# A change to a kernel

A Trainium2 kernel in Tile. Each change is traced through the code before it is run; then its result is given, and at the end why.

## The inputs

From the reference program:

~~~python
D_MODEL = 1024
BATCH = 1
SEQ = 512
DEPTH = 2
HEAD_DIM = 64
ROT_DIM = HEAD_DIM // 4
ROPE_THETA = 500000.0
NORM_EPS = 1e-6
NEG_INF = -1e30
Q_BLOCK = 128
NSA_HEADS = 8
NSA_GROUPS = 2
NSA_HPG = NSA_HEADS // NSA_GROUPS
CMP_LEN = 32
CMP_STRIDE = 16
CMP_HIDDEN = 256
SLC_LEN = 64
SLC_TOPN = 8
WINDOW = 256
SB_HEADS = 8
GLA_HEADS = 4
GLA_DK = 64
GLA_DV = 128
GLA_RANK = 16
GLA_TAU = 16.0
GLA_CHUNK = 64
FOX_HEADS = 8
BRANCH_WIDTH = 512
N_BRANCH = 4
D_FF = 4 * D_MODEL
NSA_QW = NSA_HEADS * HEAD_DIM
NSA_KVW = NSA_GROUPS * HEAD_DIM
SB_W = SB_HEADS * HEAD_DIM
FOX_W = FOX_HEADS * HEAD_DIM
SPLITS = (NSA_QW, NSA_KVW, NSA_KVW, NSA_KVW, NSA_KVW, NSA_KVW, NSA_KVW, NSA_HEADS * 3,
          SB_W, SB_W, SB_W,
          GLA_HEADS * GLA_DK, GLA_HEADS * GLA_DK, GLA_HEADS * GLA_DV, GLA_RANK, GLA_HEADS * GLA_DV,
          FOX_W, FOX_W, FOX_W, FOX_HEADS,
          N_BRANCH * D_MODEL)
D_IN = sum(SPLITS)
kernel_name = 'hybrid_nsa_sb_gla_fox_block'
def setup_inputs(seed: int = 0) -> dict:
    key = jax.random.key(seed)
    ks = jax.random.split(key, 21)
    L = DEPTH
    def nrm(k, shape, scale):
        return jax.random.normal(k, shape, jnp.float32) * scale
    x = nrm(ks[0], (BATCH, SEQ, D_MODEL), 1.0)
    offset = jax.random.randint(ks[1], (BATCH, 1), 0, 4096, dtype=jnp.int32)
    positions = jnp.arange(SEQ, dtype=jnp.int32)[None, :] + offset
    return {
        'x': x,
        'positions': positions,
        'norm_mix': 1.0 + nrm(ks[2], (L, D_MODEL), 0.02),
        'w_in': nrm(ks[3], (L, D_MODEL, D_IN), D_MODEL ** -0.5),
        'b_gate': nrm(ks[4], (L, N_BRANCH * D_MODEL), 0.02),
        'nsa_cmp_pos_k': nrm(ks[5], (L, CMP_LEN, HEAD_DIM), 0.1),
        'nsa_cmp_pos_v': nrm(ks[6], (L, CMP_LEN, HEAD_DIM), 0.1),
        'nsa_cmp_wk1': nrm(ks[7], (L, CMP_LEN * HEAD_DIM, CMP_HIDDEN), (CMP_LEN * HEAD_DIM) ** -0.5),
        'nsa_cmp_wk2': nrm(ks[8], (L, CMP_HIDDEN, HEAD_DIM), CMP_HIDDEN ** -0.5),
        'nsa_cmp_wv1': nrm(ks[9], (L, CMP_LEN * HEAD_DIM, CMP_HIDDEN), (CMP_LEN * HEAD_DIM) ** -0.5),
        'nsa_cmp_wv2': nrm(ks[10], (L, CMP_HIDDEN, HEAD_DIM), CMP_HIDDEN ** -0.5),
        'gla_w_alpha': nrm(ks[11], (L, GLA_RANK, GLA_HEADS * GLA_DK), GLA_RANK ** -0.5),
        'gla_b_alpha': nrm(ks[12], (L, GLA_HEADS * GLA_DK), 0.1),
        'gla_norm': 1.0 + nrm(ks[13], (L, GLA_DV), 0.02),
        'fox_b_f': 2.0 + nrm(ks[14], (L, FOX_HEADS), 0.1),
        'w_branch': nrm(ks[15], (L, N_BRANCH, BRANCH_WIDTH, D_MODEL), BRANCH_WIDTH ** -0.5),
        'w_out': nrm(ks[16], (L, D_MODEL, D_MODEL), D_MODEL ** -0.5),
        'norm_ff': 1.0 + nrm(ks[17], (L, D_MODEL), 0.02),
        'w_ff1': nrm(ks[18], (L, D_MODEL, D_FF), D_MODEL ** -0.5),
        'w_ff2': nrm(ks[19], (L, D_FF, D_MODEL), D_FF ** -0.5),
        'norm_final': 1.0 + nrm(ks[20], (D_MODEL,), 0.02),
    }
def setup_inputs(seed=0):
    import zlib
    import numpy as np
    out = dict(_drawn_inputs(seed))
    spreads = {}
    factors = {'b_gate': 8.0,
     'nsa_cmp_pos_k': 38.438,
     'nsa_cmp_pos_v': 2.834,
     'gla_b_alpha': 3.258,
     'gla_norm': 6.758,
     'fox_b_f': 20.978,
     'norm_final': 8.802,
     'norm_ff': 3.177}
    for name, (base, spread) in spreads.items():
        noise = np.random.default_rng([zlib.crc32(name.encode()), seed]).standard_normal(out[name].shape)
        drawn = base * np.exp(spread * noise) if base else spread * noise
        out[name] = jnp.asarray(drawn.astype(out[name].dtype))
    for name, factor in factors.items():
        out[name] = (out[name] * factor).astype(out[name].dtype)
    return out
~~~

## The kernel

This version passes the check below. Parts that the changes do not touch are left out, as marked.

~~~python
import sys
import numpy as np
import concourse.bass as bass
import concourse.tile as tile
from concourse import mybir
F32 = mybir.dt.float32
F32R = mybir.dt.float32r
I32 = mybir.dt.int32
BF16 = mybir.dt.bfloat16
AF = mybir.ActivationFunctionType
OP = mybir.AluOpType
AX = mybir.AxisListType.X
PSUM = bass.MemoryType.PSUM
DRAM = bass.MemoryType.DRAM
P = 128
S = 512
D = 1024
KT = 8
EPS = 1e-6
NEG = -1.0e30
MAGIC = 12582912.0
TWO_PI_A = 6.28125
TWO_PI_B = 0.001934051513671875
TWO_PI_C = 1.2556659646e-06
HPI = 1.5707963267948966
PI = 3.1415925
LN_SET = "natural_log_exp_and_others"
C_GMIX, C_GFF, C_BG, C_BA, C_GN, C_BF, C_PEK, C_PEV = 0, 8, 16, 48, 50, 51, 52, 68
C_GF = 84
NSMALL = 92
K_ID, K_INV, K_NI, K_ONE = 0, 128, 129, 137
K_U, K_MC, K_MF, K_B2 = 0, 128, 256, 384
NCONST = 137 + 128
GLA_LEVELS = (64, 32, 16, 8, 4, 2)
def fb(ap):
    return ap.bitcast(F32)
class Dual:
    def __init__(self, f, r):
        self._f, self._r, self.live = f, r, True
    @property
    def f(self):
        assert self.live
        return self._f
    def __getitem__(self, i):
        assert self.live
        return self._r[i]
class Kern:
    def __init__(self, tc, A, out, depth, dbg=None):
        self.tc, self.nc, self.A, self.out, self.depth = tc, tc.nc, A, out, depth
        self.dbg = dbg or {}
        self.pools = []
        self.trace = None
        self.dma_low = False
        self.cidx = 0
    TAGS = dict(wh=(2, 1024), yh=(5, 512), gt=(2, 512), v2=(4, 512), v3=(4, 768), A=(5, 512), Q1=(3, 512),
                Q2=(2, 512), m=(2, 512), r=(3, 512), p=(4, 512), sh=(3, 512), sm=(5, 64), sx=(6, 16), ng=(4,
                32), bc=(6, 1), rb=(1, 512), rt=(1, 4), hid=(1, 256), qk=(3, 512), G=(2, 512))
    def t(self, tag, cols=512, dt=F32, parts=P):
        bufs, mx = self.TAGS[tag]
        assert cols <= mx
        self.n = getattr(self, "n", 0) + 1
        return self.sb.tile([parts, cols], dt, name=f"{tag}_{self.n}", tag=tag, bufs=bufs)
    DUAL = dict(wr=(3, 1024), yl=(6, 512), e=(6, 512))
    def duals(self):
        nc = self.nc
        total = sum(n * c * 4 for n, c in self.DUAL.values())
        base = (nc.sbuf_base + 31) // 32 * 32
        self.arena = nc.alloc_sbuf_tensor("arena", [P, total // 4], F32)
        self.ring = {}
        for tag, (n, c) in self.DUAL.items():
            bufs = []
            for i in range(n):
                f = nc.alloc_sbuf_tensor_at(f"{tag}{i}f", [P, c], F32, offset=base)
                r = nc.alloc_sbuf_tensor_at(f"{tag}{i}r", [P, c], F32R, offset=base)
                bufs.append([f, r, None])
                base += c * 4
            self.ring[tag] = [0, bufs]
    def tr(self, tag):
        return self.dual(tag) if tag in self.DUAL else self.t(tag, 512, F32R)
    def dual(self, tag):
        r = self.ring[tag]
        b = r[1][r[0] % len(r[1])]
        r[0] += 1
        if b[2] is not None:
            b[2].live = False
        b[2] = Dual(b[0], b[1])
        return b[2]
    def ps(self, tag, cols=512):
        self.n = getattr(self, "n", 0) + 1
        return self.pp.tile([P, cols], F32, name=f"p{tag}_{self.n}", tag="ps" + tag,
                            bufs=self.BANKS[tag])
    def const(self, name, shape, dt=F32):
        return self.cp.tile(shape, dt, name=name, bufs=1)
    def mm(self, o, l, r, start, stop=True):
        i = self.nc.tensor.matmul(o, l, r, start=start, stop=stop, skip_group_check=True)
        if self.trace is not None:
            f = sys._getframe(1)
            b = f.f_back
            self.trace[i.ins.name] = f"{f.f_code.co_name}:{f.f_lineno}<{b.f_code.co_name}:{b.f_lineno} c{self.cidx}"
    def debug(self, name, ap, part=None):
        if name in self.dbg:
            dst = self.dbg[name]
            self.nc.sync.dma_start(dst if part is None else dst[part], ap)
    BANKS = dict(d=2, s=6)
    HI = 2000
    def hi(self):
        return self.tc.high_priority(self.HI)
    def build(self):
        tc = self.tc
        self.duals()
        with tc.tile_pool(name="cp", bufs=1) as cp, tc.tile_pool(name="sb", bufs=1) as sb, \
                tc.tile_pool(name="pp", bufs=1, space=PSUM) as pp, \
                tc.tile_pool(name="dr", bufs=1, space=DRAM) as dr:
            self.cp, self.sb, self.pp, self.dr = cp, sb, pp, dr
            self.xs = dr.tile([P, KT, S], F32, name="xs")
            with self.tc.high_priority(5000):
                self.load_small(0)
            with self.tc.high_priority(3000):
                x = self.load_x(self.A["x"])
            self.setup()
            for l in range(self.depth):
                x = self.layer(l, x)
            self.final(x)
    def load_x(self, src):
        x = []
        for k in range(KT):
            xk = self.sb.tile([P, S], F32, name=f"x{k}", tag=f"mx{k}", bufs=1)
            self.nc.sync.dma_start(xk[:], src[:, k, :])
            x.append(xk)
        return x
    def load_small(self, l):
        self.small = self.sb.tile([P, NSMALL], F32, name="small", tag="small", bufs=1)
        self.nc.sync.dma_start(self.small[:], self.A["small"][l])
    def setup(self):
        nc, A = self.nc, self.A
# ... lines 136 to 146 left out
    def setup_more(self):
        nc, A, cst = self.nc, self.A, self.cst
# ... lines 149 to 151 left out
        nc.vector.tensor_copy(maskc[:], cs2[:, K_MC:K_MC + P])
        nc.vector.tensor_copy(maskf[:], cs2[:, K_MF:K_MF + P])
        self.maskc, self.maskf = maskc[:], maskf[:]
        U8 = mybir.dt.uint8
        mask2 = self.const("mask2", [P, P], U8)
        nc.vector.tensor_copy(mask2[:], cs2[:, K_B2:K_B2 + P])
        self.mask2 = mask2[:]
        ng = 64 + 256 * (len(GLA_LEVELS) - 1)
        self.gm = self.const("gm", [P, ng], U8)
        for c0 in (0, 704):
            st = self.t("v3", 704, I32)
            n = min(704, ng - c0)
            nc.sync.dma_start(st[:, 0:n], A["gm"][:, c0:c0 + n])
            nc.vector.tensor_copy(self.gm[:, c0:c0 + n], st[:, 0:n])
        self.cmpno = self.const("cmpno", [P, S], U8)
        self.rmask = self.const("rmask", [P, S], U8)
        for d, n in ((self.cmpno, "cmp"), (self.rmask, "rmask")):
            st = self.t("r", S, I32)
            nc.sync.dma_start(st[:], A[n])
            nc.vector.tensor_copy(d[:], st[:])
        self.B = []
        for i in range(4):
            b = self.const(f"B{i}", [P, S], F32R)
            nc.gpsimd.memset(fb(b[:]), 0.0)
            if i < 2:
                nc.gpsimd.memset(fb(b[64:96, :]), -1.0)
            else:
                nc.gpsimd.memset(fb(b[96:128, :]), -1.0)
            self.B.append(b)
        self.KC, self.VC = [], []
        for i in range(2):
            v = self.const(f"VC{i}", [P, P])
            k = self.const(f"KC{i}", [P, 192])
            nc.gpsimd.memset(v[:], 0.0)
            nc.gpsimd.memset(k[:], 0.0)
            self.VC.append(v)
            self.KC.append(k)
        posi = self.t("m", S, I32)
        nc.sync.dma_start(posi[:], A["pos"][0:1, :].to_broadcast([P, S]))
        ang = self.t("p")
        nc.vector.tensor_copy(ang[:], posi[:])
        nc.vector.tensor_scalar(ang[:], ang[:], cst[:, K_INV:K_INV + 1], None, OP.mult)
        n = self.t("p")
        nc.vector.tensor_scalar(n[:], ang[:], 1.0 / (2 * np.pi), MAGIC, OP.mult, OP.add)
        nc.vector.tensor_scalar(n[:], n[:], -MAGIC, None, OP.add)
        for c in (TWO_PI_A, TWO_PI_B, TWO_PI_C):
            nc.vector.scalar_tensor_tensor(ang[:], n[:], -c, ang[:], OP.mult, OP.add)
        nc.vector.tensor_scalar(ang[:], ang[:], -PI, PI, OP.max, OP.min)
        self.Sn = self.const("Sn", [P, S])
        self.Cn = self.const("Cn", [P, S])
        nc.scalar.activation(self.Sn[:], ang[:], AF.Sin)
        nc.scalar.activation(n[:], ang[:], AF.Abs)
        nc.vector.tensor_scalar(n[:], n[:], -1.0, HPI, OP.mult, OP.add)
        last = nc.scalar.activation(self.Cn[:], n[:], AF.Sin)
        self.Sc = self.const("Sc", [P, 32])
        self.Cc = self.const("Cc", [P, 32])
        for d, s in ((self.Sc, self.Sn), (self.Cc, self.Cn)):
            nc.vector.memset(d[:], 0.0)
            nc.vector.tensor_copy(d[:, 0:31], s[:, 31:S:16])
        self.back_to_exp(last)
    def back_to_exp(self, last):
        with self.tc.high_priority():
            ld = self.nc.scalar.preload_act_table_set(LN_SET)
        self.order(last, ld)
    def order(self, a, b):
        self.tc.add_manual_dep(b.ins, a.ins.name,
                               mybir.DependencyInfo(mybir.DependencyClass.NoSync, mybir.DependencyReason.DATA),
                               reason="table order")
    def sp(self, l, c, n=1, rows=slice(0, P)):
        return self.small[rows, c:c + n]
    def chunk(self, split=True, dma_low=False):
        nc = self.nc
        i = self.cidx
        self.cidx += 1
        with self.tc.high_priority(4000 if i == 0 else 2000):
            raw = self.dual("wr")
            nc.sync.dma_start(raw.f[:], self.A["w"][i])
            if not split:
                return raw.f[:]
            wh = self.t("wh", 1024, F32R)
            nc.scalar.activation(wh[:], raw.f[:], AF.Copy)
            if dma_low:
                nc.scalar.activation(raw[:], fb(wh[:]), AF.Copy, scale=-1.0)
                nc.gpsimd.dma_start(raw[:], self.A["w"][i].bitcast(F32R), accum_op=OP.add)
            else:
                nc.vector.tensor_sub(raw[:], raw.f[:], fb(wh[:]))
        return wh, raw
    def mtile(self, xh, xl):
        wh, wl = self.chunk(dma_low=self.dma_low)
        o = self.ps(self.dtag)
        n = len(xh)
        for k in range(n):
            s = slice(k * P, (k + 1) * P)
            self.mm(o[:], wh[:, s], xh[k][:], k == 0, False)
            self.mm(o[:], wl[:, s], xh[k][:], False, False)
            self.mm(o[:], wh[:, s], xl[k][:], False, k == n - 1)
        return o
    def mhalves(self, xh, xl):
        wh, wl = self.chunk(dma_low=self.dma_low)
        for h in range(2):
            t = slice(h * 256, h * 256 + 256)
            o = self.ps(self.dtag, 256)
            for k in range(KT):
                s = slice(k * P, (k + 1) * P)
                self.mm(o[:], wh[:, s], xh[k][:, t], k == 0, False)
                self.mm(o[:], wl[:, s], xh[k][:, t], False, False)
                self.mm(o[:], wh[:, s], xl[k][:, t], False, k == KT - 1)
            yield o, t
    def vproducts(self, bank):
        acc = [self.ps(bank) for _ in range(2)]
        for half in range(2):
            wh, wl = self.chunk()
            for k in range(4):
                for t in range(4):
                    o = acc[t // 2][:, (t % 2) * 256:(t % 2) * 256 + 256]
                    kk = half * 4 + k
                    s = slice(k * 256, (k + 1) * 256)
                    ts = slice(t * P, (t + 1) * P)
                    self.mm(o, self.hh[kk][:, ts], wh[:, s], kk == 0 and t % 2 == 0, False)
                    self.mm(o, self.hl[kk][:, ts], wh[:, s], False, False)
                    self.mm(o, self.hh[kk][:, ts], wl[:, s], False, kk == 7)
        return acc
    def vtiles(self, evac, acc=None):
        acc = acc or self.vproducts("d")
        with self.hi():
            for t in range(4):
                evac(t, acc[t // 2][:, (t % 2) * 256:(t % 2) * 256 + 256])
    def rms(self, x, bank, early, in_psum=False):
        nc = self.nc
        acc = self.t("m")
        add = nc.vector.tensor_add if early else nc.gpsimd.tensor_add
        for k in range(KT):
            if k == 0:
                nc.scalar.activation(acc[:], x[k][:], AF.Square)
            else:
                sq = self.t("p")
                nc.scalar.activation(sq[:], x[k][:], AF.Square)
                add(acc[:], acc[:], sq[:])
        ss = self.ps(bank)
        for t in range(4):
            self.mm(ss[:, t:t + 1], acc[:, t * P:(t + 1) * P], self.ones[:, 0:1], t == 0)
        r = self.t("rt", 4)
        nc.vector.tensor_scalar(r[:], ss[:, 0:4], 1.0 / D, EPS, OP.mult, OP.add)
        nc.gpsimd.tensor_tensor(r[:], r[:], self.mhalf[:], OP.pow)
        dg = self.t("m")
        nc.vector.tensor_tensor(dg[:].rearrange("p (a b) -> p a b", a=4),
                                self.ident.unsqueeze(1).to_broadcast([P, 4, P]),
                                r[:].unsqueeze(2).to_broadcast([P, 4, P]), OP.mult)
        pb = self.ps(bank)
        self.mm(pb[:], self.ones, dg[:], True)
        if in_psum:
            return pb, r
        rb = self.t("rb")
        nc.scalar.activation(rb[:], pb[:], AF.Copy)
        return rb, r
    def hsplit(self, k):
        hh = self.sb.tile([P, S], F32R, name=f"hh{k}", tag=f"hh{k}", bufs=1)
        hl = self.sb.tile([P, S], F32R, name=f"hl{k}", tag=f"hl{k}", bufs=1)
        return hh, hl
    def norm_split(self, x, gcol):
        nc = self.nc
        HH, HL = [], []
        for k in range(KT):
            hh, hl = self.hsplit(k)
            g = gcol[:, k:k + 1]
            nc.scalar.activation(hh[:], x[k][:], AF.Copy, scale=g)
            nc.vector.scalar_tensor_tensor(hl[:], x[k][:], g, fb(hh[:]), OP.mult, OP.subtract)
            HH.append(hh)
            HL.append(hl)
        return HH, HL
    def scaled(self, dst, o, scale=1.0):
        with self.hi():
            self.nc.vector.scalar_tensor_tensor(dst, o, scale, self.rb[0:o.shape[0], :], OP.mult, OP.mult)
    def final(self, x):
        nc = self.nc
        g = self.sp(self.l, C_GF, 8)
        acc = self.t("m")
        for k in range(KT - 1):
            sq = acc if k == 0 else self.t("p")
            nc.scalar.activation(sq[:], x[k][:], AF.Square)
            if k > 0:
                nc.vector.tensor_add(acc[:], acc[:], sq[:])
            nc.scalar.activation(x[k][:], x[k][:], AF.Copy, scale=g[:, k:k + 1])
        k = KT - 1
        for h in range(2):
            H = slice(h * 256, h * 256 + 256)
            with self.hi():
# ... lines 339 to 342 left out
                for t in range(2):
                    self.mm(ss[:, 256 + t:257 + t], sq[:, t * P:(t + 1) * P], self.ones[:, 0:1], t == 0)
                nc.scalar.activation(x[k][:, H], x[k][:, H], AF.Copy, scale=g[:, k:k + 1])
                r = self.t("rt", 2)
                nc.vector.tensor_scalar(r[:], ss[:, 256:258], 1.0 / D, EPS, OP.mult, OP.add)
                nc.gpsimd.tensor_tensor(r[:], r[:], self.mhalf[:, 0:2], OP.pow)
                dg = self.t("r", 256)
                nc.vector.tensor_tensor(dg[:].rearrange("p (a b) -> p a b", a=2),
                                        self.ident.unsqueeze(1).to_broadcast([P, 2, P]),
                                        r[:].unsqueeze(2).to_broadcast([P, 2, P]), OP.mult)
                rb = ss[:, 0:256]
                self.mm(rb, self.ones, dg[:], True)
            for k2 in range(4):
                o = self.t("p")
                for b in range(2):
                    nc.vector.tensor_mul(o[:, b * 256:b * 256 + 256], x[2 * k2 + b][:, H], rb)
                nc.sync.dma_start(self.out[:, 2 * k2:2 * k2 + 2, H], o[:].rearrange("p (a b) -> p a b", a=2))
    def layer(self, l, x):
        nc = self.nc
        self.l = l
        if l > 0:
            self.load_small(l)
        self.hh, self.hl = self.norm_split(x, self.sp(l, C_GMIX, 8))
        p0 = self.tc.cur_priority
        acc = [self.vproducts("s") for _ in range(2)]
        with self.tc.high_priority(self.tc.cur_priority - p0):
            self.rb, self.rt = self.rms(x, "d", l == 0)
        if l == 0:
            self.setup_more()
        else:
            for k in range(KT):
                nc.sync.dma_start(self.xs[:, k, :], x[k][:])
        for c in range(2):
            self.sb_v(c, acc[c])
        self.dtag = "d"
        self.mixed, self.begun = None, set()
        self.y, self.Ab, self.st, self.cd, self.gg, self.V = {}, [None] * 4, {}, {}, {}, {}
        gens = {}
        for it in MIXERS:
            f = getattr(self, it[0])
            if it[0] in STEPS:
                g = gens.get(it[:-1])
                if g is None:
                    g = gens[it[:-1]] = f(*it[1:-1])
                next(g, None)
            else:
                f(*it[1:])
        assert all(next(g, self) is self for g in gens.values())
        self.dtag = "s"
        rtags = ["yh"] * 5 + ["yl"] * 6 + ["e"] * 5
        rtags2 = ["v3"] * 4 + ["v2"] * 4 + ["A"] * 5 + ["sh"] * 3
        HH, HL = [], []
        for k in range(KT):
            hh, hl = self.tr(rtags2[k]), self.tr(rtags2[k + 8])
            nc.scalar.activation(hh[:], self.mixed[k][:], AF.Copy)
            nc.vector.tensor_sub(hl[:], self.mixed[k][:], fb(hh[:]))
            HH.append(hh)
            HL.append(hl)
        x = self.load_x(self.A["x"] if l == 0 else self.xs)
        for m in range(KT):
            o = self.mtile(HH, HL)
            nc.vector.tensor_add(x[m][:], x[m][:], o[:])
        self.hh, self.hl = self.norm_split(x, self.sp(l, C_GFF, 8))
        self.rb, self.rt = self.rms(x, "d", False)
        for g in range(4):
            tags = rtags if g % 2 == 0 else rtags2
            RH, RL = [], []
            for m in range(8):
                o = self.mtile(self.hh, self.hl)
                r = self.t("p")
                with self.hi():
                    nc.vector.scalar_tensor_tensor(r[:], o[:], 0.0, self.rb[:], OP.max, OP.mult)
                nc.scalar.activation(r[:], r[:], AF.Square)
                rh, rl = self.tr(tags[2 * m]), self.tr(tags[2 * m + 1])
                nc.scalar.activation(rh[:], r[:], AF.Copy)
                nc.vector.tensor_sub(rl[:], r[:], fb(rh[:]))
                RH.append(rh)
                RL.append(rl)
            self.dma_low = True
            for m in range(KT):
                last = l == self.depth - 1 and g == 3 and m == KT - 1
                for o, h in self.mhalves(RH, RL) if last else ((self.mtile(RH, RL), slice(0, S)),):
                    nc.vector.tensor_add(x[m][:, h], x[m][:, h], o[:])
            self.dma_low = False
        return x
    def ysplit(self, y):
        nc = self.nc
        yh = self.t("yh", 512, F32R)
        nc.scalar.activation(yh[:], y.f[:], AF.Copy)
        nc.vector.tensor_sub(y[:], y.f[:], fb(yh[:]))
        return yh, y
    def sigmoid(self, z):
        nc = self.nc
        nc.scalar.activation(z, z, AF.Exp, scale=-1.0)
        nc.scalar.activation(z, z, AF.Ln, bias=1.0)
        nc.scalar.activation(z, z, AF.Exp, scale=-1.0)
    def branch(self, n, qt):
        nc = self.nc
        yh, yl = [a for a, _ in self.y[n]], [b for _, b in self.y[n]]
        if qt == 0:
            for i in range(4):
                self.debug(f"y{n}", fb(yh[i][:]), i)
        if self.mixed is None:
            self.mixed = [self.sb.tile([P, S], F32, name=f"mixed{k}", tag=f"mx{k}", bufs=1) for k in range(KT)]
        gt = []
        for i in range(2):
            m = qt * 2 + i
            o = self.mtile(self.hh, self.hl)
            g = self.t("gt")
            self.scaled(g[:], o[:])
            nc.vector.tensor_scalar(g[:], g[:], self.sp(self.l, C_BG + n * 8 + m), -44.0, OP.add, OP.max)
            self.sigmoid(g[:])
            gt.append(g)
        wh, wl = self.chunk()
        new = qt not in self.begun
        self.begun.add(qt)
        for j in range(2):
            m = qt * 2 + j
            o = self.ps("d")
            for k in range(4):
                s = slice(k * 256 + j * P, k * 256 + j * P + P)
                self.mm(o[:], wh[:, s], yh[k][:], k == 0, False)
                self.mm(o[:], wl[:, s], yh[k][:], False, False)
                self.mm(o[:], wh[:, s], yl[k][:], False, k == 3)
            g = gt[j][:]
            with self.hi():
                nc.vector.tensor_mul(self.mixed[m][:] if new else g, o[:], g)
            if not new:
                nc.gpsimd.tensor_add(self.mixed[m][:], self.mixed[m][:], g)
    def qk_pair(self, b_tiles=None):
        nc = self.nc
        q32, k32 = self.t("qk"), self.t("qk")
        self.scaled(q32[:], self.mtile(self.hh, self.hl)[:], 0.125)
        self.scaled(k32[:], self.mtile(self.hh, self.hl)[:])
        out = []
        for b in range(2):
            rr, ro = slice(b * 64, b * 64 + 64), slice(64 - b * 64, 128 - b * 64)
            A, Q1, Q2 = (self.t(x, 512, F32R) for x in ("A", "Q1", "Q2"))
            self.kstack(k32[rr, :], A, None if b_tiles is None else b_tiles[b], b)
            nc.scalar.activation(Q1[rr, :], q32[rr, :], AF.Copy)
            nc.vector.tensor_copy(Q1[ro, :], q32[rr, :])
            d = rr if b_tiles is None else slice(0, 64)
            nc.vector.tensor_sub(Q2[d, :], q32[rr, :], fb(Q1[rr, :]))
            out.append((A, Q1, Q2))
        return out
    def kstack(self, k, A, B, b):
        nc = self.nc
        rr, ro = slice(b * 64, b * 64 + 64), slice(64 - b * 64, 128 - b * 64)
        nc.scalar.activation(A[rr, :], k, AF.Copy)
        nc.vector.tensor_sub(A[ro, :], k, fb(A[rr, :]))
        if B is not None:
            nc.vector.tensor_copy(B[0:64, :], k)
    def regions(self, S3, win):
        w0 = 384 if win else 512
        return [(S3[0][:, 0:w0], 0), (S3[1][:, 0:384], P), (S3[2][:, 0:256], 256), (S3[2][:, 256:512], 256)]
    def pass1(self, A, Q1, win=False):
        S3 = [self.ps("s") for _ in range(3)]
        for j, (o, q0) in enumerate(self.regions(S3, win)):
            self.mm(o, A[:, j * P:(j + 1) * P], Q1[:, q0:q0 + o.shape[1]], j < 3)
        return S3
    def pass2(self, S3, B, Q2, kr, win=False):
        for j, (o, q0) in enumerate(self.regions(S3, win)):
            self.mm(o, B[kr, j * P:(j + 1) * P], Q2[kr, q0:q0 + o.shape[1]], False)
    def rowmax(self, S3, dst, win, negc=None):
        nc = self.nc
        M = self.t("m")
        dg = [S3[0][:, 0:P], S3[1][:, 0:P], S3[2][:, 0:P], S3[2][:, 384:512]]
        for j in range(4):
# ... lines 511 to 513 left out
            else:
                nc.vector.scalar_tensor_tensor(ms, dg[j], negc[j], self.maskc, OP.add, OP.add)
        if win:
            F = self.t("r", 256)
# ... lines 518 to 523 left out
        for j, (o, q0) in enumerate(offs):
# ... lines 525 to 527 left out
            else:
                nc.vector.scalar_tensor_tensor(ms, o, negc[j], ms, OP.add, OP.max)
        R = self.t("sx", 16)
        nc.vector.tensor_reduce(R[:], M[:].rearrange("p (a b) -> p a b", b=32), axis=AX, op=OP.max, apply_transpose=True)
        R4 = self.t("sm", 64, parts=32)
        r4 = R4[:].rearrange("p (a b) -> p a b", b=4)
        for i in range(4):
            nc.gpsimd.tensor_copy(r4[:, :, i], R[32 * i:32 * i + 32, :])
        m = self.t("sx", 16, parts=32)
        nc.vector.tensor_reduce(m[:], r4, axis=AX, op=OP.max)
# ... lines 538 to 540 left out
    def probs(self, S3, win=False, bias=None, strict=False):
# ... lines 542 to 547 left out
        for j, (s, q0, tl) in enumerate(srcs):
# ... lines 549 to 551 left out
            nc.scalar.activation(d, s, AF.Exp, **kw)
            nc.gpsimd.affine_select(d[:, 0:P], d[:, 0:P], [[1, P]], OP.is_gt if strict else OP.is_ge, 0.0,
                                    base=0, channel_multiplier=-1)
            if win and j < 2:
                nc.gpsimd.affine_select(d[:, 256:384], d[:, 256:384], [[-1, P]], OP.is_gt, 0.0,
                                        base=0, channel_multiplier=1)
            out.append((d, q0))
        return out
    def pv(self, o, V, pr, start=True):
        for j, (p, q0) in enumerate(pr):
            self.mm(o[:, q0:q0 + p.shape[1]], V[j], p, j == 0 and start)
    def recip(self, s, rows):
        nc = self.nc
        r = self.t("r")
        nc.scalar.activation(r[rows, :], s, AF.Ln)
        nc.scalar.activation(r[rows, :], r[rows, :], AF.Exp, scale=-1.0)
        return r
    def v_plain(self, tag, c):
        if c == 0:
            self.V[tag] = [self.t(tag, 512) for _ in range(4)]
        V, nc = self.V[tag], self.nc
        self.vtiles(lambda t, o: nc.scalar.activation(V[t][:, c * 256:c * 256 + 256], o, AF.Copy,
                                                      scale=self.rt[:, t:t + 1]))
    def sb_v(self, c, acc):
        nc = self.nc
        if c == 0:
            self.vsb = {}
        def ev(t, o):
            v = self.sb.tile([P, S], F32R, name=f"vs{t}{c}", tag=f"mx{2 * t + c}", bufs=1)
            v4 = v[:].rearrange("p (h b) -> p h b", h=4)
            o4 = o.rearrange("p (h b) -> p h b", h=4)
            r = self.rt[:, t:t + 1]
            nc.scalar.activation(v4[:, :, 0:64], o4, AF.Copy, scale=r)
            nc.vector.scalar_tensor_tensor(v4[:, :, 64:128], o4, r, fb(v4[:, :, 0:64]), OP.mult, OP.subtract)
            self.vsb[t, c] = v
        self.vtiles(ev, acc)
    def sb_qk(self, i):
        self.st[1, i] = self.qk_pair()
    def sb_att(self, i):
        nc, st = self.nc, self.st[1, i]
        y = self.dual("yl")
        W = (512, 512, 256)
        for b in range(2):
# ... lines 595 to 598 left out
            E = [self.dual("e") for _ in range(3)]
# ... lines 600 to 606 left out
            F = [e.f for e in E]
            for n in range(3):
                e, s = F[n][:, 0:W[n]], S3[n][:, 0:W[n]]
                nc.scalar.activation(e, s, AF.Abs)
                nc.scalar.activation(e, e, AF.Exp, scale=-1.0)
                nc.scalar.activation(e, e, AF.Ln, bias=1.0)
                nc.vector.scalar_tensor_tensor(e, s, 0.0, e, OP.max, OP.add)
            yield
            def strict():
                for q in (3, 2, 0, 1):
                    d = at(F, q)[:, q * P:(q + 1) * P]
                    nc.gpsimd.affine_select(d, d, [[-1, P]], OP.is_gt, 0.0, base=0, channel_multiplier=1)
            strict()
            for q in (3, 2, 0, 1):
                c = at(F, q)[:, ::-1]
                nc.vector.tensor_tensor_scan(c, self.ones[:, 0:1].to_broadcast([P, (q + 1) * P]), c, 0.0, OP.mult, OP.add)
            for n in range(3):
                e = F[n][:, 0:W[n]]
# ... lines 625 to 634 left out
            H = []
            for n in range(3):
                hh = self.t("sh", 512, F32R)
                nc.scalar.activation(hh[:, 0:W[n]], S3[n][:, 0:W[n]], AF.Copy)
                nc.vector.tensor_sub(E[n][:, 0:W[n]], S3[n][:, 0:W[n]], fb(hh[:, 0:W[n]]))
                H.append(hh)
            yield
# ... lines 642 to 647 left out
            r = self.t("r")
            nc.scalar.activation(r[rr, :], o[64:128, :], AF.Copy)
            nc.vector.tensor_add(y.f[rr, :], o[0:64, :], r[rr, :])
            if b == 0:
                yield
        self.y.setdefault(1, []).append(self.ysplit(y))
    def vpair_evac(self, V, pair0):
        nc = self.nc
        def ev(t, o):
            v = V[t][:, pair0 * 192:(pair0 + 2) * 192].rearrange("p (a b) -> p a b", b=192)
            s = o.rearrange("p (a b) -> p a b", b=128)
            nc.scalar.activation(v[:, :, 0:64], s[:, :, 0:64], AF.Copy, scale=self.rt[:, t:t + 1])
            nc.scalar.activation(v[:, :, 128:192], s[:, :, 64:128], AF.Copy, scale=self.rt[:, t:t + 1])
            nc.gpsimd.memset(v[:, :, 64:128], 1.0)
        return ev
    def fox_v(self, c):
        if c == 0:
            self.vfox = [self.t("v3", 768) for _ in range(4)]
        self.vtiles(self.vpair_evac(self.vfox, 2 * c))
    def small_proj(self):
        nc = self.nc
        o = self.mtile(self.hh, self.hl)
        self.smallp = self.sb.tile([P, S], F32, name="smallp", tag="smallp", bufs=1)
        self.scaled(self.smallp[:], o[:])
        R = slice(64, 72)
        z = self.smallp[R, :]
        nc.vector.tensor_scalar(z, z, self.sp(self.l, C_BF, 1, R), None, OP.add)
        e = self.t("m")
        self.logsig(z, e[R, :])
        c = self.t("m")
        nc.vector.tensor_tensor_scan(c[R, :], self.ones[R, 0:1].to_broadcast([8, S]), e[R, :], 0.0, OP.mult, OP.add)
        pc = self.ps("s")
        for j in range(4):
# ... lines 681 to 686 left out
        self.gd = self.dr.tile([24, S], F32, name="gd", tag="gd", bufs=2)
        nc.sync.dma_start(self.gd[:], g)
    def fox_qk(self, i):
        self.st[3, i] = self.qk_pair(self.B)
    def fox(self, i):
# ... lines 692 to 709 left out
        self.y.setdefault(3, []).append(self.ysplit(y))
    def rope(self, o, scale, r=None):
        nc = self.nc
        x = self.t("qk")
        r = x if r is None else r
        self.scaled(x[:], o[:], scale)
        s = self.t("qk")
        nc.vector.stream_shuffle(s[:], x[:], list(range(8, 16)) + list(range(0, 8)) + list(range(16, 32)))
        nc.gpsimd.tensor_mul(s[:], s[:], self.Sn[:])
        nc.vector.tensor_mul(r[:], x[:], self.Cn[:])
        nc.vector.tensor_add(r[:], r[:], s[:])
        return r
    def compress_in(self, pecol):
# ... lines 723 to 726 left out
        for hf in range(2):
# ... lines 728 to 733 left out
            for g in range(2):
                nc.gpsimd.tensor_copy(d[:, :, g * 32 + 31], self.sp(self.l, pecol + hf * 8, 8))
            out.append(d)
        return out
    def cmp_in(self, i):
        if i == 0:
            self.load_wsm(0)
            self.hid = self.t("hid", 256)
        self.cd[i] = self.compress_in((C_PEK, C_PEV)[i])
    def cmp_step(self, i, c):
        nc, d = self.nc, self.cd[i]
        w = self.chunk(False).rearrange("p (l m) -> p l m", l=4)
        o = self.ps("d", 128)
        hv = o[:].rearrange("p (t c) -> p t c", t=2)
# ... lines 748 to 757 left out
        if c == 3:
            for t in range(2):
                ht = self.hid[:, i * 128 + t * 64:i * 128 + t * 64 + 64]
                bc = self.t("bc", 1)
                nc.vector.tensor_copy(bc[:], ht[:, 31:32])
                nc.vector.tensor_scalar(ht, ht, bc[:], None, OP.add)
    def load_wsm(self, i):
        self.wsm = self.sb.tile([P, 256], F32, name=f"wsm{i}", tag="wsm", bufs=1)
        self.nc.sync.dma_start(self.wsm[:], self.A["wsm"][self.l, i])
    def nsa_k(self, i):
        kr = self.rope(self.mtile(self.hh, self.hl), 1.0)
        for g in range(2):
            A = self.t("A", 512, F32R)
            self.kstack(kr[g * 64:g * 64 + 64, :], A, self.B[2 * i + g], g)
            self.Ab[2 * i + g] = A
    def nsa_v(self):
        self.vnsa = [self.t("v2", 512) for _ in range(4)]
        self.vtiles(self.vpair_evac(self.vnsa, 0))
    def nsa_q(self, i):
        if i == 0:
            self.q, self.yn = [], [None] * 4
        self.q.append(self.rope(self.mtile(self.hh, self.hl), 0.125, self.dual("e").f))
    def cmp_out(self):
        nc, hid = self.nc, self.hid
        u = self.t("m", 256)
        nc.scalar.activation(u[:], hid[:], AF.Square)
        nc.vector.tensor_scalar(u[:], u[:], 0.044715, 1.0, OP.mult, OP.add)
        nc.vector.tensor_mul(u[:], u[:], hid[:])
        nc.vector.tensor_scalar(u[:], u[:], 1.5957691216057308, -44.0, OP.mult, OP.max)
# ... lines 787 to 795 left out
        kx = self.t("sm", 64)
        nc.scalar.activation(kx[:], kp[:], AF.Copy)
        ksh = self.t("sm", 64)
        nc.vector.stream_shuffle(ksh[:], kx[:], list(range(8, 16)) + list(range(0, 8)) + list(range(16, 32)))
# ... lines 800 to 805 left out
        for t in range(2):
            for g in range(2):
                nc.gpsimd.tensor_copy(hr5[:, t, g], g4[:, 1, t, g * 32:g * 32 + 32].unsqueeze(1).to_broadcast([P, 4, 32]))
        for g in range(2):
            K = self.KC[g]
# ... lines 811 to 819 left out
    def gate_rows(self, pi, br):
        gb = self.t("G")
        for b in range(2):
            r = (2 * pi + b) * 3 + br
            self.nc.sync.dma_start(gb[b * 64:b * 64 + 64, :], self.gd[r:r + 1, :].to_broadcast([64, S]))
        return gb
    def nsa(self, pi):
        nc = self.nc
        g, q, Ab, V = pi // 2, self.q, self.Ab, self.vnsa
        if True:
            G = [self.gate_rows(pi, 1 + br) for br in range(2)]
            add = self.yn[pi] is not None
            y = self.yn[pi] = self.yn[pi] or self.dual("yl")
            for b in range(2):
# ... lines 834 to 836 left out
                Q1, Q2 = self.t("Q1", 512, F32R), self.t("Q2", 512, F32R)
                nc.scalar.activation(Q1[rr, :], qx, AF.Copy)
                nc.vector.tensor_copy(Q1[ro, :], qx)
                nc.vector.tensor_sub(Q2[0:64, :], qx, fb(Q1[rr, :]))
                for br in range(2):
                    win = br == 1
# ... lines 843 to 850 left out
                    r = self.recip(o[slice(64 - g * 64, 128 - g * 64), :], rr)
                    nc.gpsimd.tensor_mul(r[rr, :], r[rr, :], G[br][rr, :])
                    if br == 0 and not add:
                        nc.vector.tensor_mul(y.f[rr, :], o[od, :], r[rr, :])
                    else:
                        nc.vector.tensor_mul(r[rr, :], o[od, :], r[rr, :])
                        nc.gpsimd.tensor_add(y.f[rr, :], y.f[rr, :], r[rr, :])
                    if not (b and br):
                        yield
        if add:
            self.nsa_done(pi)
    def nsa_done(self, pi):
        self.y.setdefault(0, [None] * 4)[pi] = self.ysplit(self.yn[pi])
    def nsa_cmp(self, g):
        nc, q = self.nc, self.q
        sc = self.ps("s")
        self.mm(sc[:], self.KC[g][:, 64:192], q[2 * g][:], True, False)
        self.mm(sc[:], self.KC[g][:, 0:128], q[2 * g + 1][:], False, True)
        T = self.t("m")
        nc.vector.transpose(T[:], sc[:])
        T3 = T[:].rearrange("p (a b) -> p a b", b=32)
        nc.vector.scalar_tensor_tensor(T[:], self.cmpno[:], NEG, T[:], OP.mult, OP.add)
        mx = self.t("sx", 16)
        nc.vector.tensor_reduce(mx[:], T3, axis=AX, op=OP.max)
# ... lines 875 to 877 left out
        sm = self.t("sx", 16)
        nc.vector.tensor_reduce(sm[:], T3, axis=AX, op=OP.add)
        nc.vector.tensor_scalar(sm[:], sm[:], 0.5, None, OP.max)
        nc.vector.reciprocal(sm[:], sm[:])
# ... lines 882 to 884 left out
        for pi in (2 * g, 2 * g + 1):
            yield
            G = self.gate_rows(pi, 0)
            oc = self.ps("s")
            pr = slice(64 * (pi % 2), 64 * (pi % 2) + 64)
            self.mm(oc[:], self.VC[g][pr, :], Pc[pr, :], True)
            y = self.yn[pi]
            if y is None:
# ... lines 893 to 898 left out
    def gla_v(self, c):
        self.v_plain("v3", c)
        self.vgla = self.V["v3"]
    def gla_x(self, n, i):
        if n == 0 and i == 0:
            self.gq, self.gk, self.gb = [], [], []
        o = self.mtile(self.hh, self.hl)
        x = self.dual("e").f
        self.scaled(x[:], o[:], 1.0 if n else 0.125)
        (self.gk if n else self.gq).append(x)
    def gla_b(self, i):
        nc, l, b = self.nc, self.l, self.gb
        if i == 0:
            self.load_wsm(1)
        if True:
            o = self.ps("s")
            self.mm(o[:], self.wsm[32:48, i * P:(i + 1) * P], self.smallp[32:48, :], True)
            z = self.t("m")
            nc.vector.tensor_scalar(z[:], o[:], self.sp(l, C_BA + i), None, OP.add)
            self.logsig(z[:], z[:])
            nc.vector.tensor_scalar(z[:], z[:], 1.0 / 16.0, -80.0, OP.mult, OP.max)
            bb = self.t("qk")
            nc.vector.tensor_tensor_scan(bb[:], self.rmask[:], z[:], 0.0, OP.mult, OP.add)
            b.append(bb)
    def gla_gate(self, j):
        nc = self.nc
        o = self.mtile(self.hh, self.hl)
        g = self.t("sh")
        self.scaled(g[:], o[:])
        u = self.t("m")
        self.logsig(g[:], u[:])
        nc.scalar.activation(u[:], u[:], AF.Exp)
        nc.gpsimd.tensor_mul(g[:], g[:], u[:])
        self.gg[j] = g
    def gla(self, i):
# ... lines 934 to 937 left out
        if True:
            QZ = [self.t("G") for _ in range(2)]
            for z in QZ:
                nc.gpsimd.memset(z[:], 0.0)
            b3 = c64(b[i][:])
            tot = self.t("sx", 8)
            nc.vector.tensor_copy(tot[:], b3[:, :, 63])
            F = self.t("sx", 16)
# ... lines 946 to 977 left out
            for rr in hr:
                a, c = self.ps("s"), self.ps("s")
                self.mm(a[:, 0:P], w1[rr, 0:P], w1[rr, P:256], True)
                self.mm(a[:, P:384], w2[rr, 0:P], w2[rr, 256:512], False)
                self.mm(c[:, 0:256], w2[rr, P:256], w2[rr, 256:512], True)
                self.mm(c[:, 256:384], w1[rr, 256:384], w1[rr, 384:512], False)
                oa, oc = self.t("A", 384), self.t("A", 384)
                nc.scalar.activation(oa[:], a[:, 0:384], AF.Copy)
                nc.scalar.activation(oc[:], c[:, 0:384], AF.Copy)
                offd.append((oa, oc))
            yield
# ... lines 989 to 992 left out
            nc.scalar.activation(qe[:], d[:], AF.Exp)
            nc.scalar.activation(ke[:], d[:], AF.Exp, scale=-1.0)
            nc.vector.tensor_mul(qe[:], qe[:], q[i][:])
            nc.vector.tensor_mul(ke[:], ke[:], k[i][:])
# ... lines 997 to 1005 left out
            for li, hf in enumerate(GLA_LEVELS):
# ... lines 1007 to 1010 left out
                if hf == 64:
                    kt = k64
                    for hh, rr in enumerate(hr):
                        nc.scalar.activation(qz[rr, hh * 256:hh * 256 + 256].rearrange("p (n t) -> p n t", t=64),
                                             v4(q64[:])[rr, :, 1, :], AF.Copy)
                else:
                    e = self.t("p")
# ... lines 1018 to 1041 left out
            for hh in range(2):
# ... lines 1043 to 1046 left out
                o = self.ps("s")
                self.mm(o[:, P:512], V[0][:, vs], oa[:], True)
                self.mm(o[:, 0:P], V[0][:, vs], at[:, 0:P], False)
                self.mm(o[:, P:256], V[1][:, vs], at[:, P:256], False)
# ... lines 1051 to 1056 left out
                ss = self.ps("s")
                self.mm(ss[:], self.ones, sq[:], True)
                r = self.t("r")
                nc.scalar.activation(r[:], ss[:], AF.Ln, bias=self.eps[:], scale=1.0 / P)
                nc.scalar.activation(r[:], r[:], AF.Exp, scale=-0.5)
                y = self.dual("e")
                nc.vector.tensor_mul(y.f[:], o[:], r[:])
                nc.vector.scalar_tensor_tensor(y.f[:], y.f[:], self.sp(l, C_GN), gate[hh][:], OP.mult, OP.mult)
                ys.append(self.ysplit(y))
    def logsig(self, z, out):
        nc = self.nc
        e = self.t("r")
        r = e[z.start_partition():z.start_partition() + z.shape[0], :]
        nc.scalar.activation(r, z, AF.Abs)
        nc.scalar.activation(r, r, AF.Exp, scale=-1.0)
        nc.scalar.activation(r, r, AF.Ln, bias=1.0)
        nc.vector.scalar_tensor_tensor(out, z, 0.0, r, OP.min, OP.subtract)
def _kxm(w, c0):
    k = w.shape[0] // P
    return w[:, c0:c0 + P].reshape(k, P, P).transpose(1, 0, 2).reshape(P, k * P)
def _cols(w, cols):
    z = np.zeros((w.shape[0], P), w.dtype)
    for dst, src, n in cols:
        z[:, dst:dst + n] = w[:, src:src + n]
    return z
STEPS = dict(sb_att=8, fox=4, nsa=8, nsa_cmp=3, gla=11)
MIXERS = [tuple(int(a) if a.isdigit() else a for a in w.split(".")) for w in """
# ... lines 1084 to 1097 left out
branch.2.1 branch.2.0 branch.2.2 branch.2.3
""".split()]
def weight_stream(inp, l):
    w = inp["w_in"][l]
    out = []
    mt = lambda c: out.append(_kxm(w, c))
    def vt(cols, halves=(0, 1)):
        for half in halves:
            out.append(w[half * 512:(half + 1) * 512][:, cols].reshape(4, P, 256).transpose(1, 0, 2).reshape(P, 1024))
# ... lines 1107 to 1110 left out
    def branch(n, qt):
        for i in range(2):
            mt(5936 + n * 1024 + (qt * 2 + i) * P)
        c = qt * 256
        out.append(inp["w_branch"][l][n][:, c:c + 256].reshape(4, P, 256).transpose(1, 0, 2).reshape(P, 1024))
    def qk(q0, k0, i):
        mt(q0 + i * P)
        mt(k0 + i * P)
# ... lines 1119 to 1140 left out
def constants():
# ... lines 1142 to 1159 left out
    for li, h in enumerate(GLA_LEVELS):
# ... lines 1161 to 1163 left out
        else:
            g[:, 64 + (li - 1) * 256:64 + li * 256] = np.tile(mk, (1, 4))
    return c, c2, g, cmp
def host_arrays(inp, depth):
# ... lines 1168 to 1191 left out
    f["rmask"] = np.tile((np.arange(S) % 64 != 0).astype(np.int32), (P, 1))
    return f
DEPTH = 2
def kernel(**inputs):
# ... lines 1196 to 1199 left out
    A = {k: nc.dram_tensor(f"in_{k}", v.shape, mybir.dt.from_np(v.dtype), kind="ExternalInput").ap()
         for k, v in arrays.items()}
    out = nc.dram_tensor("out_y", (P, KT, S), F32, kind="ExternalOutput").ap()
    with tile.TileContext(nc, schedule_with_timeline_sim=True) as tc:
        Kern(tc, A, out, DEPTH).build()
    r = run_bass_kernel_spmd(nc, [{f"in_{k}": v for k, v in arrays.items()}], core_ids=[0])
# ... lines 1206 to 1208 left out
~~~

## The check

Each version is built for the chip and then run in the instruction-level simulator with its race detector on. The run must end, and the outputs must be finite and agree with the reference within bounds. A version can fail by a data race, a semaphore race, a deadlock, NaN or inf, wrong values, a read of memory that it has not written, or a refusal by the build. The simulator fills memory that was never written with NaN and refuses most reads of bytes that still belong to an earlier tile. Tile gives a tile its slot at its first write; tiles of one tag take their slots in the order in which the code first writes them, while other ready work may be reordered; a deadlock over slots is found when the kernel is built.

## Change 1, to the kernel above

~~~diff
--- before.py
+++ after.py
@@ -231,8 +231,8 @@
             wh = self.t("wh", 1024, F32R)
             nc.scalar.activation(wh[:], raw.f[:], AF.Copy)
             if dma_low:
-                nc.scalar.activation(raw[:], fb(wh[:]), AF.Copy, scale=-1.0)
-                nc.gpsimd.dma_start(raw[:], self.A["w"][i].bitcast(F32R), accum_op=OP.add)
+                nc.scalar.activation(raw.f[:], fb(wh[:]), AF.Copy, scale=-1.0)
+                nc.gpsimd.dma_start(raw.f[:], self.A["w"][i], accum_op=OP.add)
             else:
                 nc.vector.tensor_sub(raw[:], raw.f[:], fb(wh[:]))
         return wh, raw
~~~

### Trace

1. The single hunk is in `chunk`, branch `if dma_low:`, and has two lines.
   - The negating ACTIVATE now writes `raw.f[:]` (handle `wr{i}f`, F32) where it wrote `raw[:]` (handle `wr{i}r`, F32R).
   - The accumulating GpSimd DMA now targets `raw.f[:]` with source `self.A["w"][i]`, with both `F32R` typings gone.
   - The ring `wr` (3 slots, [128, 1024], 4 KiB per partition each) is unchanged. No PSUM bank, pool tag, shape or index moves.

2. Are the bytes the same? `duals` makes `f` with `alloc_sbuf_tensor_at(..., F32, offset=base)` and `r` with the same `offset=base` in F32R, and only then runs `base += c * 4`. Slot 0 covers base to base+4096, slot 1 the next 4096 bytes, slot 2 the next. F32 and F32R are both counted at `c * 4` bytes, so `raw.f[:]` names exactly the bytes that `wl[:, s]` reads through `__getitem__`, which returns `self._r[i]`. All 1024 columns of 128 partitions are written before `mtile` reads its eight 128-column slices.

3. Which chunks take this branch? `self.dma_low = True` is set before the second-product loop of each feed-forward group `g` and cleared after it. In `g = 0`, `m = 0` a chunk takes slot s, `m = 1` slot s+1, `m = 2` slot s+2, and `m = 3` reuses slot s. Middle trips repeat this. On the last layer's `g = 3`, `m = 7`, `mhalves` calls `chunk` once and reads the same pair for both halves. `vproducts` and `branch` leave `dma_low` at its default.

4. Does the order survive when the writer is `f` and the reader `r`? Within one chunk the sequence is: sync DMA writes `raw.f`, ACTIVATE reads it into `wh`, ACTIVATE writes `raw.f` from `wh`, and the GpSimd DMA adds to `raw.f`. These last two and the first now share one handle, so their order is at least as visible as before. The new cross-handle edge is DMA write of `f` to matmul read of `r`.

   The printed code already needs cross-handle edges: a reused slot's `nc.sync.dma_start(raw.f[:], ...)` must wait for matmuls that read the previous chunk as `raw[:]`, and `tensor_sub(raw[:], raw.f[:], ...)` must follow that load. Both order accesses through different handles at one address. The reuse at `m = 3` would race in the starting kernel if tracking went by handle name, and that kernel passes a race detector. The overlap is therefore tracked by address, and the new edge has the same form.

5. Is the accumulating DMA itself ordered and legal? The Trainium skill's DMA page says accumulate is SWDGE only, and that an accumulate reads its destination and writes later, so earlier accesses must be complete. It is issued from `nc.gpsimd`; its earlier writer is the ACTIVATE on the same bytes, and its source is a DRAM input that nothing writes. F32 to F32 is no cast. F32 output from an ACTIVATE in SBUF is the form used throughout.

6. Do the values change? `wh` is F32R, so `-1.0 * wh` holds rounded values and is exact in F32. Adding `w` in fp32 gives `w - wh`, a cancellation of two nearby numbers and so exact. Before, the same difference was typed F32R. What remains is only the low bits of `w`, so a rounding skipped at the write is an error on a term that is already a small correction. No finite-value failure follows.

7. Could the build object to an F32R matmul operand whose latest bytes were written as F32? The Trainium skill does not say that such a producer rule exists.
   - `B` shows an F32 write under an F32R operand: `nc.gpsimd.memset(fb(b[:]), 0.0)` fills an F32R tile, and `pass2` uses that tile as stationary operand. A constant fill is weaker evidence than a computed write.
   - The paired handles already let the F32 load write the bytes of `wr{i}r`. Handle `r` itself keeps F32R writers, since `tensor_sub(raw[:], ...)` runs for the many ordinary chunks that cycle through all three slots.
   - A check that follows the last writer by address would still see the difference. No printed line shows one, so this stays a residual risk.

8. Liveness: `raw.f` asserts `self.live`, and `dual` kills a handle only when its slot is taken again, three chunks later. `mtile` reads `wl` before calling `chunk` again, so neither assertion fires.

9. Weighing: the riskiest new access is the matmul's read of `wl[:, s]` through `r` after the DMA wrote `f`. The identical `offset=base` and the address-based ordering that slot reuse already requires close it. The values stay the same to within the correction's own rounding. The forecast is that the version passes, with a builder rule on F32R producers as the chief remaining doubt.

Verdict before the run: it passes the check (chance of passing: 62 in 100).

### Result

The version read memory that it had not written, or went out of bounds.

~~~text
RuntimeError: Attempt to read data for sbuf tensor wr2r_60 (id: 12) accessed memory that's potentially conflicting with
  - wr2f_59 (line 73, 
~~~

## Trying a fix

The message refuses a read through wr2r_60, the F32R handle of slot 2 of ring `wr`, because the bytes still belong to wr2f_59, the F32 handle at the same offset. Line 73 belongs to wr2f_59, and the text is cut after it. In `chunk`, with `dma_low` set, the load, the negating ACTIVATE and, by the second changed line, the accumulating DMA all write `raw.f[:]`. Nothing writes `raw[:]`, so `mtile` reads `wl[:, s]` through a handle that does not hold the bytes. Equal addresses and correct order do not transfer them. The other path ends with `tensor_sub(raw[:], raw.f[:], ...)`, a read through `f` and a write through `r`. The repair must supply such a last write; one in `chunk` covers both `mtile` and `mhalves`. `ysplit` already has it.

~~~diff
--- before.py
+++ after.py
@@ -234,4 +234,5 @@
                 nc.scalar.activation(raw.f[:], fb(wh[:]), AF.Copy, scale=-1.0)
                 nc.gpsimd.dma_start(raw.f[:], self.A["w"][i], accum_op=OP.add)
+                nc.scalar.activation(raw[:], raw.f[:], AF.Copy)
             else:
                 nc.vector.tensor_sub(raw[:], raw.f[:], fb(wh[:]))
~~~

The F32 ACTIVATE and F32 accumulating DMA stay. The added copy reads the sum through `raw.f`, which owns it, and writes the same bytes through `raw`, so every later matmul reads a handle that was written last, with F32R values. No slot or space is added. The copy must wait for the DMA, which depends only on earlier work, so a cycle is unlikely. An in-place ACTIVATE over two handles is the chief new form. Chance of passing: 90 in 100.

The patched version passed the check.

The run confirms that a last write through `raw[:]` ends the refusal, and that both F32 lines can stay; it was not run on a chip. The patch only quiets the check: the added ACTIVATE copies the residual onto its own bytes so that they belong to `raw`, and it mends nothing that a chip would meet.

## Why change 1 failed

The rule, from the check's text and the message, is that most reads, this matmul's among them, are refused while their bytes still belong to another tensor; sharing an address is not enough. In the starting kernel both branches of `chunk` wrote `raw[:]` before the matmuls read it, which handed the bytes to `r`. By the code, the address holds the intended residual in the failing version too, so this is an objection of the checker.

On a chip. Only the checker objects to this; by the code and the pages no harm to the result on a chip follows (not run).

The trace in hindsight. Step 4 went wrong. It took `nc.sync.dma_start(raw.f[:], ...)` after matmul reads of `raw[:]`, and `tensor_sub(raw[:], raw.f[:], ...)` after the load, as having "the same form" as the new edge. The first is a write over a read, and a write takes the bytes over. The second reads through `f`, the handle that was written. Neither reads `r` after a write to `f`; address-based ordering does not answer who owns the bytes. Step 9 picked the right access, the read of `wl[:, s]`, but wrongly held that the shared offset and that ordering close it.

Step 7 came near, with "A check that follows the last writer by address would still see the difference", but asked about type and left it as a residual risk. Its `B` example, `fb(b[:])`, is a bitcast of one tensor, not a second allocation. Its ordinary chunks do not help, since each reload through `f` undoes them.

The printed users showed the pattern that the patched version follows: `ysplit` reads `y.f[:]`, writes `y[:]`, and only then returns `y`.

To carry over. Where two tensors are allocated at one offset and a change moves a write from one handle to the other, check which handle wrote last before each read, separately from whether the accesses are ordered.
